# A change to a kernel

A Trainium2 kernel in Tile for eight cores. Each change is traced through the code before it is run; then its result is given, and at the end why.

## The inputs

From the reference program:

~~~python
D_MODEL = 1024
BATCH = 1
SEQ = 1024
DEPTH = 1
HEAD_DIM = 64
N_HEADS = D_MODEL // HEAD_DIM
N_HEADS_SB = N_HEADS // 2
N_HEADS_DIL = N_HEADS - N_HEADS_SB
D_SB = N_HEADS_SB * HEAD_DIM
D_DIL = N_HEADS_DIL * HEAD_DIM
D_IN = 3 * D_SB + 3 * D_DIL
D_FF = 2816
DILATED_PATTERNS = ((128, 1), (512, 4), (2048, 16))
BLOCK = 128
ROPE_THETA = 10000.0
RMS_EPS = 1e-6
HALF_STEP = 0.5
kernel_name = 'hybrid_stickbreak_dilated_macaron'
_drawn_inputs = setup_float32
def setup_float32(seed: int = 0) -> dict:
    key = jax.random.key(0)
    ks = jax.random.split(key, 16)
    def normal(k, shape, scale):
        return jax.random.normal(k, shape, jnp.float32) * scale
    def gain(k, shape):
        return 1.0 + 0.02 * jax.random.normal(k, shape, jnp.float32)
    dm, df = D_MODEL ** -0.5, D_FF ** -0.5
    return {
        'x': normal(ks[0], (BATCH, SEQ, D_MODEL), 1.0),
        'ffn1_norm': gain(ks[1], (DEPTH, D_MODEL)),
        'ffn1_w_gate': normal(ks[2], (DEPTH, D_MODEL, D_FF), dm),
        'ffn1_w_up': normal(ks[3], (DEPTH, D_MODEL, D_FF), dm),
        'ffn1_w_down': normal(ks[4], (DEPTH, D_FF, D_MODEL), df),
        'mix_norm': gain(ks[5], (DEPTH, D_MODEL)),
        'w_in': normal(ks[6], (DEPTH, D_MODEL, D_IN), dm),
        'sb_out_norm': gain(ks[7], (DEPTH, D_SB)),
        'dil_out_norm': gain(ks[8], (DEPTH, D_DIL)),
        'w_out': normal(ks[9], (DEPTH, D_MODEL, D_MODEL), dm),
        'ffn2_norm': gain(ks[10], (DEPTH, D_MODEL)),
        'ffn2_w_gate': normal(ks[11], (DEPTH, D_MODEL, D_FF), dm),
        'ffn2_w_up': normal(ks[12], (DEPTH, D_MODEL, D_FF), dm),
        'ffn2_w_down': normal(ks[13], (DEPTH, D_FF, D_MODEL), df),
        'final_norm': gain(ks[14], (D_MODEL,)),
    }
def setup_float32(seed=0):
    import zlib
    import numpy as np
    out = dict(_drawn_inputs(seed))
    spreads = {}
    factors = {'ffn1_norm': 5.052,
     'sb_out_norm': 5.703,
     'dil_out_norm': 5.956,
     'ffn2_norm': 8.0,
     'final_norm': 2.873}
    for name, (base, spread) in spreads.items():
        noise = np.random.default_rng([zlib.crc32(name.encode()), seed]).standard_normal(out[name].shape)
        drawn = base * np.exp(spread * noise) if base else spread * noise
        out[name] = jnp.asarray(drawn.astype(out[name].dtype))
    for name, factor in factors.items():
        out[name] = (out[name] * factor).astype(out[name].dtype)
    return out
def setup_inputs():
    return {k: jnp.asarray(v).astype(jnp.bfloat16) for k, v in setup_float32(0).items()}
~~~

## The kernel

This version passes the check below. Parts that the changes do not touch are left out, as marked.

~~~python
import numpy as np
import ml_dtypes
import concourse.bass as bass
import concourse.tile as tile
from concourse import mybir
from concourse.libnrt import (
    PhysicalAddress,
    get_dma_mask_from_physical,
    logical_to_physical_core_id,
)
BF = mybir.dt.bfloat16
FP = mybir.dt.float16
F32 = mybir.dt.float32
I32 = mybir.dt.int32
ALU = mybir.AluOpType
ACT = mybir.ActivationFunctionType
AX = mybir.AxisListType
ENG = mybir.EngineType
GROUPS = [list(range(8))]
D, S, EPS = 1024, 1024, 1e-6
NK = 8
NM = 11
def input_shard_spec():
    return {
        "ffn1_w_gate": (None, None, "hbm"),
        "ffn1_w_up": (None, None, "hbm"),
        "ffn1_w_down": (None, "hbm", None),
        "ffn2_w_gate": (None, None, "hbm"),
        "ffn2_w_up": (None, None, "hbm"),
        "ffn2_w_down": (None, "hbm", None),
    }
def _tables():
    half = 32
# ... lines 34 to 65 left out
def _route(arm, to_rank):
    rank = arm.logical % 8
    dst = logical_to_physical_core_id(arm.logical - rank + to_rank(rank), arm.node_id_4)
    mask = get_dma_mask_from_physical(int(arm) % 128, dst)
    return PhysicalAddress.from_phys(dst, node_id=arm.node_id_4), rank, mask
class Flag:
    def __init__(self):
        self.t = None
class Order:
    LAT = {"PE": 0.3, "ACT": 0.2, "DVE": 0.15, "POOL": 0.1}
    WINDOW = 0.3
    AGAIN = {"PE": 0.0, "ACT": 0.1, "DVE": 0.07, "POOL": 0.0}
    def __init__(self, slots):
        self.free = dict.fromkeys(self.LAT, 0.0)
        self.slots = {k: [0.0] * n for k, n in slots.items()}
        self.turn = dict.fromkeys(slots, 0)
        self.held = {k: [] for k in slots}
        self.tasks = []
        self.table = None
        self.now = 0.0
        self.cur = None
        self.filler = None
        self.mode = "F"
    @staticmethod
    def _mode(q):
        return q[3] if len(q) > 3 else "F"
    def spawn(self, gen, prio=5, at=None):
        t = {"g": gen, "r": self.now if at is None else at, "p": prio, "q": None, "end": 0.0}
        t["same"], t["eng"] = t["r"], None
        self.tasks.append(t)
        self._advance(t)
    def _advance(self, t):
        prev, self.cur = self.cur, t
        try:
            t["q"] = t["g"].send(t.pop("choice", None))
        except StopIteration:
            self.tasks.remove(t)
        self.cur = prev
    def set(self, flag, delay=0.0):
        flag.t = self.cur["r"] + delay
    def rel(self, tag):
        k = self.held[tag].pop(0)
        self.slots[tag][k] = self.cur["end"]
    def run(self):
        while self.tasks:
            moved = True
            while moved:
                moved = False
                for t in list(self.tasks):
                    if t not in self.tasks:
                        continue
                    q = t["q"]
                    if q[0] == "wait" and q[1].t is not None:
                        t["r"] = max(t["r"], q[1].t)
                        t["same"] = max(t["same"], q[1].t)
                        self._advance(t)
                        moved = True
            ready = []
            options = [
# ... lines 125 to 128 left out
            for t, q in options:
                rank = t["p"]
                if q[0] == "op":
                    st = max(t["same"] if q[1] == t["eng"] else t["r"], self.free[q[1]])
                    if q[1] == "ACT" and len(q) > 3 and q[3] != self.table:
                        st += 1.3
                    if q[1] == "PE" and self._mode(q) != self.mode:
                        rank += 3
                elif q[0] == "acq":
                    k = self.turn[q[1]]
                    if self.slots[q[1]][k] is None:
# ... lines 140 to 144 left out
            assert ready, [t["q"] for t in self.tasks]
            first = min(ready, key=lambda c: c[0])
            st, _, t, _, q = min(
                (c for c in ready if c[3] == first[3] and c[0] <= first[0] + self.WINDOW),
                key=lambda c: (c[1], c[0]),
            )
            if t["q"][0] == "alt":
                t["choice"] = q[1]
            if q[0] == "acq":
                k = self.turn[q[1]]
                self.slots_free = self.slots[q[1]][k]
# ... lines 156 to 160 left out
            else:
                self.now = st
                if q[1] == "PE" and self.filler:
                    for _ in range(int((st - self.free["PE"] - 0.5) / 0.14)):
                        self.filler()
                e = st + q[2]
                self.free[q[1]] = e
                if q[1] == "PE":
                    if self._mode(q) != self.mode:
                        self.mode = self._mode(q)
                        self.free[q[1]] = e = e + 0.11
                elif len(q) > 3:
                    self.table = q[3]
# ... lines 174 to 177 left out
def kernel(tc: tile.TileContext, ins: dict, outs: list) -> None:
    nc = tc.nc
    with (
        tc.sbuf_pool(name="const", bufs=1) as cp,
        tc.sbuf_pool(name="wts", bufs=1) as wp,
        tc.sbuf_pool(name="act", bufs=1) as ap,
        tc.psum_pool(name="ps", bufs=1) as ps,
    ):
        sh = {}
        for h in range(2):
            sh["rx1", h] = ap.tile([128, 512], BF, name=f"rx1_{h}")
            sh["rx3", h] = ap.tile([128, 512], BF, name=f"rx3_{h}")
            sh["xall", h] = ap.tile([128, 8, NK, 64], BF, name=f"xall_{h}")
            sh["oall", h] = ap.tile([128, 8, 64], BF, name=f"oall_{h}")
            sh["xa", h] = ap.tile([128, 2, NK, 64], BF, name=f"xa_{h}")
        with tc.collective(
            replica_groups=GROUPS, shared_outs=[t[:] for t in sh.values()], sems=14
        ) as cc:
            with tc.manual_schedule(
                engines={ENG.PE, ENG.Activation, ENG.DVE, ENG.Pool}
            ):
                _body(nc, tc, cc, ins, outs[0], cp, wp, ap, ps, sh)
def _body(nc, tc, cc, ins, out, cp, wp, ap, ps, sh):
    th, tb, tcs, tln, tfo = _tables()
    th_d = nc.inline_tensor(th, name="tab_h")
    tb_d = nc.inline_tensor(tb, name="tab_b")
    tcs_d = nc.inline_tensor(tcs, name="tab_cs")
    tln_d = nc.inline_tensor(tln, name="tab_ln")
    tfo_d = nc.inline_tensor(tfo, name="tab_fo")
    names = [(n, h) for n in ("rx1", "ag", "a2a", "x2", "rx3", "y") for h in range(2)]
    names += [("y", 2), ("rx3", 2)]
    sem = dict(zip(names, cc.sems))
    pid = nc.sync.partition_id()
    oth = nc.s_assert_within(pid + 1 - (pid % 2) * 2, 0, 7)
    def hold(d, after):
        tc.add_manual_dep(
            d.ins, after.ins.name,
            mybir.DependencyInfo(mybir.DependencyClass.Sync, mybir.DependencyReason.DATA),
            reason="prefetch behind the exchange",
        )
    class Ffn:
        def __init__(self, pre):
            self.wg = wp.tile([128, NK, NM * 128], BF, name="wg", tag="wg")
            self.wu = wp.tile([128, NK, NM * 128], BF, name="wu", tag="wu")
            self.wd = wp.tile([128, NM, D], BF, name="wd", tag="wd")
            sg = ins[pre + "_w_gate"][0].rearrange("(k p) f -> p k f", p=128)
            su = ins[pre + "_w_up"][0].rearrange("(k p) f -> p k f", p=128)
            sd = ins[pre + "_w_down"][0].rearrange("(m p) d -> p m d", p=128)
            self.src = {"g": (self.wg, sg), "u": (self.wu, su), "d": (self.wd, sd)}
        def load(self, which, a, b, k0=0, k1=NK, eng=nc.sync):
            t, s = self.src[which]
            if which == "d":
                return eng.dma_start(out=t[:, a:b, :], in_=s[:, a:b, :])
            c = slice(a * 128, b * 128)
            return eng.dma_start(out=t[:, k0:k1, c], in_=s[:, k0:k1, c])
    xin = ins["x"][0]
    early = tc.sbuf_pool(name="early", bufs=1)
    pools = [early.__enter__()]
    xt = [pools[-1].tile([128, D], BF, name=f"xt{h}") for h in range(2)]
    def load_x(h):
        nc.sync.dma_start(out=xt[h][0:64, :], in_=xin[bass.ds(pid * 64 + h * 512, 64), :])
        nc.sync.dma_start(out=xt[h][64:128, :], in_=xin[bass.ds(oth * 64 + h * 512, 64), :])
    warm = cp.tile([128, 512], BF, name="warm")
    nc.vector.memset(warm[:], 0.0)
    dummy = cp.tile([128, 1], F32, name="dummy")
    nc.scalar.activation(dummy[:], warm[:, 0:1], ACT.Sqrt)
    f1 = Ffn("ffn1")
    load_x(0)
    tabb = cp.tile([128, 384], BF, name="tabb")
    nc.scalar.dma_start(out=tabb[:], in_=tb_d[:, :])
    ident, perm, blk = tabb[:, 0:128], tabb[:, 128:256], tabb[:, 256:258]
    graw1 = cp.tile([8, 128], BF, name="graw1")
    nc.scalar.dma_start(out=graw1[:], in_=ins["ffn1_norm"][0, :].rearrange("(k p) -> k p", p=128))
    f1.load("g", 0, 2, 0, 4, nc.scalar)
    load_x(1)
    f1.load("g", 0, 2, 4, 8)
    f1.load("u", 0, 2)
    f1.load("g", 2, 4)
    f1.load("u", 2, 4)
    graw = cp.tile([8, 128], BF, name="graw")
    for nm, c0 in (("sb_out_norm", 0), ("dil_out_norm", 64)):
        nc.sync.dma_start(
            out=graw[:, c0 : c0 + 64], in_=ins[nm][0, :].rearrange("(k p) -> k p", p=64)
        )
    for a, b in ((4, 6), (6, 8), (8, 11)):
        f1.load("g", a, b)
        f1.load("u", a, b)
    for a, b in ((0, 4), (4, 8), (8, 11)):
        f1.load("d", a, b)
    xp = []
    for h in range(2):
        t = ap.tile([128, 512], BF, name=f"xp{h}")
        for c in range(2):
            nc.sync.dma_start(
                out=t[64 * c : 64 * c + 64, :],
                in_=xin[bass.ds(pid * 64 + h * 512, 64), c * 512 : c * 512 + 512],
            )
        xp.append(t)
    wide = {}
    def wide_gain(nm, src):
        t = cp.tile([128, 512], BF, name="g_" + nm)
        for c in range(2):
            nc.sync.dma_start(
                out=t[64 * c : 64 * c + 64, :],
                in_=src[c * 512 : c * 512 + 512].unsqueeze(0).to_broadcast([64, 512]),
            )
        wide[nm] = t
    wide_gain("mix", ins["mix_norm"][0])
    fold = cp.tile([128, 128], F32, name="fold")
    nc.sync.dma_start(out=fold[:], in_=tfo_d[:, 0:128])
    win = cp.tile([128, NK, 384], BF, name="win")
    win_src = ins["w_in"][0].rearrange("(k p) f -> p k f", p=128)
    for slot, grp in enumerate((0, 3, 1, 4, 2, 5)):
        nc.sync.dma_start(
            out=win[:, :, slot * 64 : slot * 64 + 64],
            in_=win_src[:, :, bass.ds(pid * 64 + grp * 512, 64)],
        )
    gain = cp.tile([128, 16], F32, name="gain")
    epst = cp.tile([128, 1], F32, name="epst")
    nc.gpsimd.memset(epst[:], EPS)
    nhalf = cp.tile([128, 1], F32, name="nhalf")
    nc.gpsimd.memset(nhalf[:], -0.5)
    qscale = cp.tile([128, 1], F32, name="qscale")
    nc.gpsimd.memset(qscale[0:64, :], 0.125)
    nc.gpsimd.memset(qscale[64:128, :], 1.0)
    first_half = (0, 0)
    SLOTS = dict(g=2, u=2, c=2, o=1, e=1, s=1)
    od = Order(SLOTS | dict(w=4, p=2, pT=2, t=1, raw=2))
    small = ps.tile([128, 512], F32, name="small", tag="e", bufs=1)
    def pst(shape, dtype, name, tag):
        if tag == "s":
            return small[:, 256 : 256 + shape[1]]
        if tag == "e":
            n = int(np.prod(shape[1:])) * (2 if dtype == BF else 4) // 4
            v = small[:, 0:n]
            if dtype == BF:
                v = v.bitcast(BF)
            return v.rearrange("p (a b) -> p a b", a=shape[1]) if len(shape) == 3 else v
        return ps.tile(shape, dtype, name=name, tag=tag, bufs=SLOTS[tag])
    def wt(shape, dtype, name, bufs=1):
        return ap.tile(shape, dtype, name=name, tag=name, bufs=bufs)
    def lt(shape, dtype, name, bufs=1):
        return pools[-1].tile(shape, dtype, name=name, tag=name, bufs=bufs)
    def flags(*names):
        return {(n, h): Flag() for n in names for h in range(2)}
    fl = flags(
        "xT", "hT", "hT2", "rx1", "own1", "xall", "q", "k", "v", "sps", "oall", "xa", "rx3", "own3"
    )
    def op(e, us, table=None):
        return ("op", e, us) if table is None else ("op", e, us, table)
    def wait(f):
        return ("wait", f)
    def acq(tag):
        return ("acq", tag)
    def either(on_act, on_dve):
        return ("alt", (("ACT", on_act), ("DVE", on_dve)))
    def move(eng, dst, src, scale=None):
        if eng == "ACT":
            nc.scalar.activation(dst, src, ACT.Copy, scale=1.0 if scale is None else scale)
        elif scale is None:
            nc.vector.tensor_copy(dst, src)
        else:
            nc.vector.tensor_scalar(dst, src, scale, None, op0=ALU.mult)
    def act(cols):
        return 0.06 + cols * 0.00084
    def rstd(ss, n, name, tag=None):
        y = wt(list(ss.shape), F32, "y" + name)
        v = wt(list(ss.shape), F32, "v" + name)
        yield op("DVE", 0.07)
        nc.vector.tensor_scalar(v[:], ss, EPS, None, op0=ALU.add)
        yield op("POOL", 0.35 + 0.16 * ss.shape[1])
        nc.gpsimd.tensor_tensor(
            y[:], v[:], nhalf[:].to_broadcast(list(ss.shape)), op=ALU.pow
        )
        if tag:
            od.rel(tag)
        return y
    def rstd_act(ss, n, name, tag=None):
        y = wt(list(ss.shape), F32, "y" + name)
        yield op("ACT", 0.2, "sqrt")
        nc.scalar.activation(y[:], ss, ACT.Sqrt, scale=1.0 if tag else 1.0 / n, bias=epst[:])
        if tag:
            od.rel(tag)
        yield op("DVE", 0.07)
        nc.vector.reciprocal(y[:], y[:])
        return y
    def gate_up(f, rhs, hT, a, b, fast, tags, done, prio):
        c = b - a
        yield acq(tags[0])
        pg = pst([128, 4, 128], F32, "pg", tags[0])
        yield acq(tags[1])
        pu = pst([128, 4, 128], F32, "pu", tags[1])
        mid = Flag()
        for w, p in ((f.wg, pg), (f.wu, pu)):
            for m in range(c):
                yield op("PE", 0.53)
                for k in range(NK):
                    nc.tensor.matmul(
# ... lines 376 to 378 left out
            if p is pg:
                od.set(mid)
        full = Flag()
        od.set(full)
        def evict():
            sg = wt([128, 4, 128], F32, "sg", bufs=2)
            yield wait(mid)
            if fast:
                yield op("ACT", act(c * 128), "silu")
                nc.scalar.activation(sg[:, :c, :], pg[:, :c, :], ACT.Silu)
                od.rel(tags[0])
                yield wait(full)
                yield op("DVE", 0.07 + c * 0.1)
                nc.vector.tensor_tensor(hT[:, a:b, :], sg[:, :c, :], pu[:, :c, :], op=ALU.mult)
                od.rel(tags[1])
            else:
                yield op("ACT", act(c * 128), "exp")
# ... lines 396 to 399 left out
                )
                od.rel(tags[0])
                yield wait(full)
                yield op("DVE", 0.07 + c * 0.133)
                nc.vector.tensor_tensor(hT[:, a:b, :], sg[:, :c, :], pu[:, :c, :], op=ALU.mult)
                od.rel(tags[1])
            if done is not None:
                od.set(done)
        od.spawn(evict(), prio, at=mid.t)
    last_down = [None]
    def down(f, hT, own):
        t0 = 0 if own else 64
        yield acq("c")
        po = pst([128, 512], F32, "pdn", "c")
        for m in range(NM):
            yield op("PE", 0.268, "C")
            for c in range(2):
                last_down[0] = nc.tensor.matmul(
                    po[64 * c : 64 * c + 64, :], hT[:, m, t0 : t0 + 64],
                    f.wd[:, m, c * 512 : c * 512 + 512], start=(m == 0), stop=(m == NM - 1),
                )
        return po
    def down_quarters(f, hT, own, a, po):
        t0 = (0 if own else 64) + 32 * a
        for m in range(NM):
            yield op("PE", 0.136, "D")
            for q in range(4):
                last_down[0] = nc.tensor.matmul(
                    po[32 * q : 32 * q + 32, 0:256], hT[:, m, t0 : t0 + 32],
                    f.wd[:, m, q * 256 : q * 256 + 256], start=(m == 0), stop=(m == NM - 1),
                )
    def to_peer(dst, src, sm):
        inc = None
        for arm in tc.SwitchCoreId([ENG.Pool], n=128):
            pa, rank, mask = _route(arm, lambda r: r ^ 1)
            cc.remote_dma(
                dst, src, remote_sem=sm, pid=pa.pnc, routing_id=pa.rid, dma_engine_mask=mask
            )
            inc = mask.bit_count()
        cc.wait_inc(sm, inc, acquire=[dst])
    def send_partner(po, rx, sm, factor, flag):
        tx = wt([128, 512], BF, "tx")
        eng = yield either(act(512), 0.6)
        move(eng, tx[:], po[:], factor)
        od.rel("c")
        yield op("POOL", 1.0)
        to_peer(rx[:], tx[:], sm)
        od.set(flag, 1.0)
    def norm_of(x, name, by_act=False):
        ss = wt([128, 1], F32, "ss" + name)
        junk = wt([128, 512], BF, "junk")
        yield op("ACT", act(512) + 0.1)
        nc.scalar.activation(junk[:], x[:], ACT.Square, accum_out=ss[:])
        yield acq("s")
        pf = pst([128, 1], F32, "pf", "s")
        yield op("PE", 0.15)
        nc.tensor.matmul(pf[:], fold[:], ss[:], start=True, stop=True)
        return (yield from (rstd_act if by_act else rstd)(pf[:], D, name, "s"))
    def transposed(x, r, dst, g):
        xn = []
        for b in range(2):
            cols = slice(256 * b, 256 * b + 256)
            xn.append(wt([128, 256], BF, f"xn{b}"))
            yield op("DVE", 0.33)
            nc.vector.scalar_tensor_tensor(
                xn[b][:], x[:, cols], r[:], g[:, cols], op0=ALU.mult, op1=ALU.mult
            )
        yield acq("e")
        pt = pst([128, 4, 128], BF, "ptx", "e")
        for b in range(2):
            yield op("PE", 0.13)
            for c in range(2):
                nc.tensor.transpose(
                    pt[:, 2 * b + c, :], xn[b][:, c * 128 : c * 128 + 128], ident
                )
        to = dst.rearrange("p (H c) t -> p c H t", H=2)
        src = pt[:].rearrange("p c (H t) -> p c H t", H=2)
        other = Flag()
        def second():
            yield op("DVE", 0.2)
            nc.vector.tensor_copy(to[:, 2:4], src[:, 2:4])
            od.set(other)
        od.spawn(second(), -8, at=od.cur["r"])
        yield op("ACT", act(256))
        nc.scalar.copy(to[:, 0:2], src[:, 0:2])
        yield wait(other)
        od.rel("e")
    def keep_warm():
        nc.tensor.matmul(small[:, 264:512], warm[:, 0:128], warm[:, 0:248], start=True, stop=True)
    for i in range(44):
        keep_warm()
    def gains_in(src, c0, n):
        yield acq("e")
        gp = pst([128, 32], BF, "gp", "e")
        yield op("PE", 0.1)
        nc.tensor.transpose(gp[:, :n], src[:], ident[:n, :n])
        yield op("DVE", 0.1)
        nc.vector.tensor_copy(gain[:, c0 : c0 + n], gp[:, :n])
        od.rel("e")
    xT = [lt([128, NK, 128], BF, f"xT{h}") for h in range(2)]
    def first_norm(h):
        ss = wt([128, 2], F32, f"ss0{h}")
        s1 = wt([128, 1], F32, f"s10{h}")
        junk = wt([128, 512], BF, "junk")
        junkv = lt([128, 512], BF, "junkv", bufs=2)
        sq = Flag()
        def on_act():
            yield op("ACT", act(512) + 0.1)
            nc.scalar.activation(junk[:], xt[h][:, 0:512], ACT.Square, accum_out=ss[:, 0:1])
            od.set(sq)
        od.spawn(on_act(), h)
        yield op("DVE", 0.6)
        nc.vector.scalar_tensor_tensor(
            junkv[:], xt[h][:, 512:], 1.0, xt[h][:, 512:], op0=ALU.mult, op1=ALU.mult,
            accum_out=ss[:, 1:2],
        )
        yield wait(sq)
        yield op("DVE", 0.07)
        nc.vector.tensor_tensor(s1[:], ss[:, 0:1], ss[:, 1:2], op=ALU.add)
        r = yield from rstd_act(s1[:], D, f"a{h}")
        xn = lt([128, D], BF, "xn0", bufs=2)
        def half(c, done):
            cols = slice(512 * c, 512 * c + 512)
            yield op("DVE", 0.27)
            nc.vector.tensor_scalar(xn[:, cols], xt[h][:, cols], r[:], None, op0=ALU.mult)
            yield acq("c")
            pt = pst([128, 4, 128], BF, "pt0", "c")
            yield op("PE", 0.27)
            for k in range(4):
                nc.tensor.transpose(
                    pt[:, k, :], xn[:, (4 * c + k) * 128 : (4 * c + k + 1) * 128], ident
                )
            if c == 0:
                yield op("DVE", 0.6)
                nc.vector.tensor_tensor(
                    xT[h][:, 0:4, :], pt[:],
                    gain[:, 0:4].unsqueeze(2).to_broadcast([128, 4, 128]), op=ALU.mult,
                )
            else:
                yield op("ACT", 1.0)
                for k in range(4):
                    nc.scalar.activation(
                        xT[h][:, 4 + k, :], pt[:, k, :], ACT.Copy, scale=gain[:, 4 + k : 5 + k]
                    )
            od.rel("c")
            od.set(done)
        od.spawn(half(1, fl["xT", h]), h, at=od.cur["r"])
        yield from half(0, Flag())
    hT = [wt([128, NM, 128], BF, f"hT{h}") for h in range(2)]
    xr = [wt([128, 512], F32, f"xr_{h}") for h in range(2)]
    xnT = [wt([128, NK, 64], BF, f"xnT{h}") for h in range(2)]
    def finish_residual(h, po, src, rx, fac):
        base = wt([128, 512], F32, "base")
        yield op("DVE", 0.6)
        nc.vector.tensor_tensor(base[:], src[:], rx[:], op=ALU.add)
        yield op("DVE", 0.6)
        nc.vector.scalar_tensor_tensor(
            xr[h][:], po[:], fac, base[:], op0=ALU.mult, op1=ALU.add
        )
        od.rel("c")
    def first_chain(h, po):
        yield wait(fl["rx1", h])
        yield from finish_residual(h, po, xp[h], sh["rx1", h], 0.5)
        r = yield from norm_of(xr[h], f"m{h}")
        yield from transposed(xr[h], r, xnT[h][:], wide["mix"])
        yield op("POOL", 4.0)
        cc.remote_dma_broadcast_einops(
            sh["xall", h][:], xnT[h][:], remote_sem=sem["ag", h], repeat="R p k t -> S p R k t"
        )
        cc.wait_inc(sem["ag", h], 16, acquire=[sh["xall", h][:]])
        od.set(fl["xall", h], 1.0)
    late = {}
    def late_tables():
        tabh = cp.tile([128, 512], FP, name="tabh")
        ds = [nc.sync.dma_start(out=tabh[:], in_=th_d[:, :])]
        cs = cp.tile([128, 2 * S], BF, name="cs")
        ds.append(nc.sync.dma_start(out=cs[:], in_=tcs_d[:, :]))
        lnc = cp.tile([128, S], F32, name="lnc")
        ds.append(nc.sync.dma_start(out=lnc[:], in_=tln_d[:, :]))
        for d in ds:
            hold(d, last_down[0])
        late.update(tabh=tabh, cs=cs, lnc=lnc)
    def ffn1():
        def G(h, a, b, done=None):
            yield from gate_up(
                f1, lambda k: xT[h][:, k, :], hT[h], a, b, True, "gu", done, 4
            )
        def D(h):
            po = yield from down(f1, hT[h], False)
            od.spawn(send_partner(po, sh["rx1", h], sem["rx1", h], 0.5, fl["rx1", h]), -10,
                     at=od.cur["r"])
            po = yield from down(f1, hT[h], True)
            od.set(fl["own1", h])
            od.spawn(first_chain(h, po), -10, at=od.cur["r"])
        yield wait(fl["xT", 0])
        yield from G(0, 0, 2)
        yield wait(fl["xT", 1])
        yield from G(1, 0, 2)
        yield from G(0, 2, 4)
        yield from G(1, 2, 4)
        yield from G(0, 4, 8)
        yield from G(1, 4, 8)
        yield from G(0, 8, 11, fl["hT", 0])
        yield wait(fl["hT", 0])
        yield from D(0)
        late_tables()
        yield from G(1, 8, 11, fl["hT", 1])
        yield wait(fl["hT", 1])
        yield from D(1)
    f2 = None
    qT, kT, v, raw = [], [], [], {}
    mixer = tc.sbuf_pool(name="mixer", bufs=1)
    def open_mixer():
        early.__exit__(None, None, None)
        pools.append(mixer.__enter__())
        qT.extend(lt([128, 512], BF, f"qT{h}") for h in range(2))
        kT.extend(lt([128, S], BF, f"kT{b}") for b in range(2))
        nc.gpsimd.memset(kT[0][64:128, :], 0.0)
        v.append(lt([128, 8, 128], BF, "v"))
    todo = []
    def prefetch_start():
        nonlocal f2
        f2 = Ffn("ffn2")
        wout = cp.tile([128, NK, D], BF, name="wout")
        wo = ins["w_out"][0].rearrange("(h r p) d -> r h p d", h=2, p=64)
        late["wout"] = wout
        cuts = ((0, 2), (2, 4), (4, 6), (6, 8), (8, 11))
        todo.extend((q,) for q in range(8))
        todo.extend((w, a, b, k, k + 4) for a, b in cuts for w in "gu" for k in (0, 4))
        todo.extend(("d", a, a + 1) for a in range(NM))
        late["wo"] = wo
    def prefetch(n, after):
        after = [after] * 3
        for _ in range(min(n, len(todo))):
            piece = todo.pop(0)
            if len(piece) > 1:
                d = f2.load(*piece)
            else:
                d = nc.sync.dma_start(
                    out=late["wout"][:, piece[0], :], in_=late["wo"][piece[0]]
                )
            hold(d, after[0])
            after = after[1:] + [d]
    def load_fgain():
        wide_gain("final", ins["final_norm"])
    def preload():
        yield op("ACT", 0.1, "sp")
        nc.scalar.activation(dummy[:], epst[:], ACT.Softplus)
    scaled = Flag()
    def scale_wout():
        for q in range(8):
            w = late["wout"][:, q, :]
            if q % 2:
                yield op("DVE", 0.36)
                nc.vector.tensor_scalar(w, w, gain[:, 8 + q : 9 + q], None, op0=ALU.mult)
            else:
                yield op("POOL", 1.0)
                nc.gpsimd.tensor_scalar(w, w, gain[:, 8 + q : 9 + q], None, op0=ALU.mult)
        od.set(scaled)
    def rope(h, which, p, tag):
        yield acq("raw")
        r_ = lt([128, 512], BF, "raw", bufs=2)
        if which == 0:
            eng = yield either(act(512), 0.6)
            move(eng, r_[:], p[:], qscale[:])
        else:
# ... lines 666 to 668 left out
            move(eng, kT[0][0:64, h * 512 : h * 512 + 512], r_[0:64, :])
        od.rel(tag)
        yield acq("c")
        p = pst([128, 512], F32, "prp", "c")
        yield op("PE", 0.27)
        nc.tensor.matmul(p[:], perm, r_[:], start=True, stop=True)
        yield acq("t")
        t1 = lt([128, 512], BF, "t1")
        t2 = lt([128, 512], BF, "t2")
        cs = late["cs"]
        yield op("DVE", 0.34)
        nc.vector.tensor_tensor(t1[:], r_[:], cs[:, h * 512 : h * 512 + 512], op=ALU.mult)
        od.rel("raw")
        yield op("DVE", 0.6)
        nc.vector.tensor_tensor(
            t2[:], p[:], cs[:, S + h * 512 : S + h * 512 + 512], op=ALU.mult
        )
        od.rel("c")
        if which == 0:
            yield op("DVE", 0.34)
            nc.vector.tensor_tensor(qT[h][:], t1[:], t2[:], op=ALU.add)
        else:
# ... lines 691 to 693 left out
            )
        od.rel("t")
        od.set(fl["qk"[which], h])
    def v_rows(h, p, tag):
        vT = lt([128, 512], BF, "vT", bufs=2)
        eng = yield either(act(512), 0.6)
        move(eng, vT[:], p[:])
        od.rel(tag)
        yield acq("e")
        pt = pst([128, 4, 128], BF, "pvt", "e")
        yield op("PE", 0.27)
        for t in range(4):
            nc.tensor.transpose(pt[:, t, :], vT[:, t * 128 : t * 128 + 128], ident)
        eng = yield either(act(512), 0.34)
        move(eng, v[0][:, 4 * h : 4 * h + 4, :], pt[:])
        od.rel("e")
        od.set(fl["v", h])
    def qkv(h):
        yield wait(fl["xall", h])
        yield wait(fl["own1", 1])
        for which in range(3):
            tag = "ggu"[which] if h == 0 else "c"
            yield acq(tag)
            if h == 0 and which == 0:
                open_mixer()
            p = pst([128, 512], F32, "pqk", tag)
            first = None
            for k in range(NK):
                yield op("PE", 0.263)
                mm = nc.tensor.matmul(
                    p[:], win[:, k, 128 * which : 128 * which + 128], sh["xall", h][:, :, k, :],
                    start=(k == 0), stop=(k == NK - 1),
                )
                first = first or mm
            if which == 0:
                if h == 0:
                    od.filler = keep_warm
                    od.spawn(preload(), 9, at=od.cur["r"])
                    prefetch_start()
                    prefetch(8, first)
                    wide_gain("ffn2", ins["ffn2_norm"][0])
                    prefetch(2, first)
                    od.spawn(scale_wout(), 0, at=od.cur["r"] + 5)
                else:
                    prefetch(len(todo), first)
                    load_fgain()
            od.spawn(rope(h, which, p, tag) if which < 2 else v_rows(h, p, tag), first_half[h] - 2, at=od.cur["r"])
    def sb_z(h, i, rows):
        o = max(0, 128 * i - 512 * h)
        pz = pst([128, 512], F32, "pz", "u")
        nc.tensor.matmul(
            pz[:, o:], kT[0][0:rows, 128 * i : 128 * i + 128], qT[h][0:rows, o:],
            start=True, stop=True,
        )
        return pz, o
    def sb_mask(h, i, pz, o):
        if i >= 4 * h:
            nc.tensor.matmul(
                pz[:, o : o + 128], late["tabh"][:, 256:384], late["tabh"][:, 384:512],
                start=False, stop=False, skip_group_check=True,
            )
    sp, run, zms, pTs, ws = {}, {}, {}, {}, {}
# ... lines 756 to 759 left out
    read = {j: Flag() for j in range(4)}
    fz = [Flag() for _ in range(8)]
    fp = [Flag() for _ in range(8)]
    def softplus(h, i, pz, o):
        t = lt([128, 512], FP, f"sp{i}")
        sp[h, i] = t
        yield op("ACT", act(512 - o), "sp")
        nc.scalar.activation(t[:, o:], pz[:, o:], ACT.Softplus)
        od.rel("u")
        od.set(fs[h, i])
        if i == 0:
            od.set(fl["sps", h])
    def runs(h):
        last = 4 * h + 3
        od.set(fr[h, last])
        for i in range(last - 1, -1, -1):
# ... lines 776 to 793 left out
            od.set(fr[h, i])
    def dl_max(h, j, piece, pd, c0, c1):
        if piece == 0:
            zms[j] = (
# ... lines 798 to 847 left out
    def dl_row(h, j):
        yield wait(fl["sps", h])
        yield wait(fz[j])
        yield acq("p")
        n = 128 * (j + 1)
        zm, _, mm = zms[j]
# ... lines 854 to 878 left out
    def sb_rows(h):
        yield wait(fl["sps", h])
        for i in range(4 * h + 4):
            yield wait(fr[h, i])
# ... lines 883 to 903 left out
    def sb_exp(h, i, pz, o):
        w = lt([128, 512], BF, "w", bufs=4)
        yield op("ACT", act(512 - o), "exp")
        nc.scalar.activation(w[:, o:], pz[:, o:], ACT.Exp)
        od.rel("u")
        ws[h, i] = (w, o)
        od.set(fw[h, i])
    def values(h):
# ... lines 912 to 942 left out
        other = Flag()
        def second():
            eng = yield either(act(256), 0.34)
            move(eng, oT[:, 256:], po[:, 256:])
            od.set(other)
        od.spawn(second(), -9, at=od.cur["r"])
        eng = yield either(act(256), 0.34)
        move(eng, oT[:, 0:256], po[:, 0:256])
        yield wait(other)
        od.rel("o")
        yield op("POOL", 1.2)
# ... lines 954 to 956 left out
        )
        cc.wait_inc(sem["a2a", h], 16, acquire=[sh["oall", h][:]])
        od.set(fl["oall", h], 1.2)
    def out_proj(h):
        yield wait(fl["oall", h])
        oall, xa = sh["oall", h], sh["xa", h]
        sq = wt([128, 8, 64], BF, "sq")
# ... lines 964 to 987 left out
        for q in range(8):
            yield op("PE", 0.268, "Q")
            for b in range(2):
                rows = slice(64 * b, 64 * b + 64)
                for c in range(2):
                    nc.tensor.matmul(
                        pw[b][64 * c : 64 * c + 64, :], oall[rows, q, :],
                        late["wout"][rows, q, c * 512 : c * 512 + 512], start=(q == 0),
                        stop=(q == 7),
                    )
        yield wait(ready)
        for b in range(2):
# ... lines 1000 to 1002 left out
            )
            od.rel("co"[b])
        r = yield from norm_of(xr[h], "f")
        yield from transposed(xr[h], r, xa[:, 0], wide["ffn2"])
        yield op("POOL", 1.0)
        to_peer(xa[:, 1], xa[:, 0], sem["x2", h])
        od.set(fl["xa", h], 1.0)
    yalls = [sh["xall", h][:].rearrange("p r k t -> p r (k t)") for h in range(2)]
    yo = xp
    quarters = {}
    based = [Flag() for _ in range(2)]
    quarter_in = [Flag() for _ in range(2)]
    def send_quarter(a, po):
        cols = slice(256 * a, 256 * a + 256)
        tx = lt([128, 512], BF, "raw", bufs=2)[:, 0:256]
        yield op("ACT", act(256))
        nc.scalar.activation(tx, po[:, 0:256], ACT.Copy, scale=0.25)
        od.rel("c")
        yield op("POOL", 1.0)
        to_peer(sh["rx3", 1][:, cols], tx, sem["rx3", 1 + a])
        od.set(quarter_in[a], 1.0)
    def prepare_quarters():
        yield wait(fl["xa", 1])
        yield op("ACT", 0.01)
        x2 = lt([128, 1024], F32, "zm3")
        for a in range(2):
            for q in range(4):
                r0 = 64 * (q // 2) + 32 * a
                nc.sync.dma_start(
                    out=x2[32 * q : 32 * q + 32, 256 * a : 256 * a + 256],
                    in_=xr[1][r0 : r0 + 32, 256 * (q % 2) : 256 * (q % 2) + 256],
                )
        g = cp.tile([128, 512], BF, name="g_quarters", tag="g_ffn2")
        for q in range(4):
            nc.sync.dma_start(
                out=g[32 * q : 32 * q + 32, 0:256],
                in_=ins["final_norm"][q * 256 : q * 256 + 256]
# ... lines 1040 to 1042 left out
        f4 = cp.tile([128, 128], F32, name="fold_quarters", tag="g_mix")
        nc.sync.dma_start(out=f4[:], in_=tfo_d[:, 128:256])
        quarters.update(x2=x2, g=g, fold=f4)
        base = wt([128, 512], F32, "base")
        quarters["base"] = base
        for a in range(2):
            cols = slice(256 * a, 256 * a + 256)
            yield wait(quarter_in[a])
            yield op("DVE", 0.33)
            nc.vector.tensor_tensor(base[:, cols], x2[:, cols], sh["rx3", 1][:, cols], op=ALU.add)
            od.set(based[a])
    def final_quarters(a, po):
# ... lines 1055 to 1060 left out
        )
        od.rel("c")
        ss = wt([128, 1], F32, f"ssq{a}")
        junk = wt([128, 512], BF, "junk")
        yield op("ACT", act(256) + 0.1)
        nc.scalar.activation(junk[:, 0:256], x3, ACT.Square, accum_out=ss[:])
        yield acq("s")
        pf = pst([128, 1], F32, "pf", "s")
        yield op("PE", 0.15)
        nc.tensor.matmul(pf[:], quarters["fold"][:], ss[:], start=True, stop=True)
        r = yield from rstd_act(pf[:], D, f"q{a}", "s")
        yield op("DVE", 0.33)
# ... lines 1073 to 1077 left out
        for q in range(4):
            if a == 1 and q % 2:
                yield op("ACT", 0.1)
            (nc.sync, nc.scalar if a == 1 else nc.sync)[q % 2].dma_start(
                out=out[0, 512:1024, q * 256 : q * 256 + 256].rearrange(
                    "(r a t) f -> a t r f", a=2, t=32
# ... lines 1084 to 1086 left out
    def to_first(h, cols, sm):
        yall = yalls[h]
        for arm in tc.SwitchCoreId([ENG.Pool], n=128):
            pa, rank, mask = _route(arm, lambda r: 0)
            cc.remote_dma(
                yall[:, rank, cols], yo[h][:, cols], remote_sem=sm, pid=pa.pnc, routing_id=pa.rid,
                dma_engine_mask=mask,
            )
# ... lines 1095 to 1103 left out
    def final(h, po):
        yield wait(fl["rx3", h])
        yield from finish_residual(h, po, xr[h], sh["rx3", h], 0.25)
        r = yield from norm_of(xr[h], "y")
        yield op("DVE", 0.6)
# ... lines 1109 to 1113 left out
        for c in range(2):
            nc.sync.dma_start(
                out=out[0, h * 512 : h * 512 + 512, c * 512 : c * 512 + 512].rearrange(
                    "(r t) f -> t r f", t=64
                ),
                in_=yalls[h][64 * c : 64 * c + 64, :, :],
            )
    def ffn2():
        tags = {0: "gg", 1: "gu"}
        for h in range(2):
            yield wait(fl["xa", h])
            od.filler = None
            for a, b in ((0, 4), (4, 8), (8, 11)):
                yield from gate_up(
                    f2, lambda k: sh["xa", h][:, :, k, :], hT[h], a, b, False, tags[h],
                    fl["hT2", h] if b == NM else None, 4,
                )
            if h == 1:
                yield op("ACT", 0.05, "sqrt")
                nc.scalar.activation(dummy[:], epst[:], ACT.Sqrt)
            yield wait(fl["hT2", h])
            if h == 0:
                po = yield from down(f2, hT[h], False)
                od.spawn(send_partner(po, sh["rx3", h], sem["rx3", h], 0.25, fl["rx3", h]), 0,
                         at=od.cur["r"])
                po = yield from down(f2, hT[h], True)
                od.spawn(final(h, po), 0, at=od.cur["r"])
                continue
            for own in (False, True):
                for a in range(2):
                    yield acq("c")
                    po = pst([128, 512], F32, "pdn", "c")
                    yield from down_quarters(f2, hT[h], own, a, po)
                    od.spawn((final_quarters if own else send_quarter)(a, po), -9,
                             at=od.cur["r"])
    od.table = "sqrt"
    od.free.update(PE=7.0, ACT=4.0, DVE=2.0)
    od.spawn(gains_in(graw1, 0, 8), 0, at=4.0)
    od.spawn(gains_in(graw, 8, 8), 0, at=22.0)
    od.spawn(first_norm(0), 0, at=5.1)
    od.spawn(first_norm(1), 1, at=6.3)
    od.spawn(ffn1(), 4)
    for h in range(2):
        od.spawn(qkv(h), first_half[h] + 1)
        od.spawn(scores(h), first_half[h])
        od.spawn(out_proj(h), -9)
    od.spawn(ffn2(), 6)
    od.spawn(prepare_quarters(), 0)
    od.run()
    mixer.__exit__(None, None, None)
~~~

## The check

Each version is built for the chip and then run in the instruction-level simulator with its race detector on. The run must end, and the outputs must be finite and agree with the reference within bounds. A version can fail by a data race, a semaphore race, a deadlock, NaN or inf, wrong values, a read of memory that it has not written, or a refusal by the build. The simulator fills memory that was never written with NaN and refuses most reads of bytes that still belong to an earlier tile. Tile gives a tile its slot at its first write; tiles of one tag take their slots in the order in which the code first writes them, while other ready work may be reordered; a deadlock over slots is found when the kernel is built.

## Change 1, to the kernel above

~~~diff
--- before.py
+++ after.py
@@ -208,7 +208,11 @@
     names += [("y", 2), ("rx3", 2)]
     sem = dict(zip(names, cc.sems))
     pid = nc.sync.partition_id()
-    oth = nc.s_assert_within(pid + 1 - (pid % 2) * 2, 0, 7)
+    pid_act = nc.scalar.partition_id()
+    oth = nc.s_assert_within(
+        pid_act + 1 - (pid_act % 2) * 2, 0, 7,
+        skip_runtime_bounds_check_because="the other index of a pair of indices below 8",
+    )
     def hold(d, after):
         tc.add_manual_dep(
             d.ins, after.ins.name,
@@ -236,11 +240,10 @@
     xt = [pools[-1].tile([128, D], BF, name=f"xt{h}") for h in range(2)]
     def load_x(h):
         nc.sync.dma_start(out=xt[h][0:64, :], in_=xin[bass.ds(pid * 64 + h * 512, 64), :])
-        nc.sync.dma_start(out=xt[h][64:128, :], in_=xin[bass.ds(oth * 64 + h * 512, 64), :])
+        nc.scalar.dma_start(out=xt[h][64:128, :], in_=xin[bass.ds(oth * 64 + h * 512, 64), :])
     warm = cp.tile([128, 512], BF, name="warm")
     nc.vector.memset(warm[:], 0.0)
     dummy = cp.tile([128, 1], F32, name="dummy")
-    nc.scalar.activation(dummy[:], warm[:, 0:1], ACT.Sqrt)
     f1 = Ffn("ffn1")
     load_x(0)
     tabb = cp.tile([128, 384], BF, name="tabb")
@@ -248,9 +251,9 @@
     ident, perm, blk = tabb[:, 0:128], tabb[:, 128:256], tabb[:, 256:258]
     graw1 = cp.tile([8, 128], BF, name="graw1")
     nc.scalar.dma_start(out=graw1[:], in_=ins["ffn1_norm"][0, :].rearrange("(k p) -> k p", p=128))
-    f1.load("g", 0, 2, 0, 4, nc.scalar)
     load_x(1)
-    f1.load("g", 0, 2, 4, 8)
+    nc.scalar.activation(dummy[:], warm[:, 0:1], ACT.Sqrt)
+    f1.load("g", 0, 2)
     f1.load("u", 0, 2)
     f1.load("g", 2, 4)
     f1.load("u", 2, 4)
@@ -321,7 +324,7 @@
     def flags(*names):
         return {(n, h): Flag() for n in names for h in range(2)}
     fl = flags(
-        "xT", "hT", "hT2", "rx1", "own1", "xall", "q", "k", "v", "sps", "oall", "xa", "rx3", "own3"
+        "xT", "xT0", "hT", "hT2", "rx1", "own1", "xall", "q", "k", "v", "sps", "oall", "xa", "rx3", "own3"
     )
     def op(e, us, table=None):
         return ("op", e, us) if table is None else ("op", e, us, table)
@@ -486,16 +489,23 @@
         od.rel("e")
     def keep_warm():
         nc.tensor.matmul(small[:, 264:512], warm[:, 0:128], warm[:, 0:248], start=True, stop=True)
-    for i in range(44):
+    for i in range(28):
         keep_warm()
-    def gains_in(src, c0, n):
-        yield acq("e")
+    def gains_in(src, c0, n, first=False):
+        if not first:
+            yield acq("e")
         gp = pst([128, 32], BF, "gp", "e")
         yield op("PE", 0.1)
         nc.tensor.transpose(gp[:, :n], src[:], ident[:n, :n])
         yield op("DVE", 0.1)
         nc.vector.tensor_copy(gain[:, c0 : c0 + n], gp[:, :n])
-        od.rel("e")
+        if not first:
+            od.rel("e")
+    for g in (gains_in(graw1, 0, 8, True),):
+        for _ in g:
+            pass
+    for i in range(8):
+        keep_warm()
     xT = [lt([128, NK, 128], BF, f"xT{h}") for h in range(2)]
     def first_norm(h):
         ss = wt([128, 2], F32, f"ss0{h}")
@@ -507,7 +517,7 @@
             yield op("ACT", act(512) + 0.1)
             nc.scalar.activation(junk[:], xt[h][:, 0:512], ACT.Square, accum_out=ss[:, 0:1])
             od.set(sq)
-        od.spawn(on_act(), h)
+        od.spawn(on_act(), 9 * h)
         yield op("DVE", 0.6)
         nc.vector.scalar_tensor_tensor(
             junkv[:], xt[h][:, 512:], 1.0, xt[h][:, 512:], op0=ALU.mult, op1=ALU.mult,
@@ -544,7 +554,7 @@
             od.rel("c")
             od.set(done)
         od.spawn(half(1, fl["xT", h]), h, at=od.cur["r"])
-        yield from half(0, Flag())
+        yield from half(0, fl["xT0", h])
     hT = [wt([128, NM, 128], BF, f"hT{h}") for h in range(2)]
     xr = [wt([128, 512], F32, f"xr_{h}") for h in range(2)]
     xnT = [wt([128, NK, 64], BF, f"xnT{h}") for h in range(2)]
@@ -592,8 +602,10 @@
             od.set(fl["own1", h])
             od.spawn(first_chain(h, po), -10, at=od.cur["r"])
         yield wait(fl["xT", 0])
+        yield wait(fl["xT0", 0])
         yield from G(0, 0, 2)
         yield wait(fl["xT", 1])
+        yield wait(fl["xT0", 1])
         yield from G(1, 0, 2)
         yield from G(0, 2, 4)
         yield from G(1, 2, 4)
@@ -1147,11 +1159,10 @@
                     od.spawn((final_quarters if own else send_quarter)(a, po), -9,
                              at=od.cur["r"])
     od.table = "sqrt"
-    od.free.update(PE=7.0, ACT=4.0, DVE=2.0)
-    od.spawn(gains_in(graw1, 0, 8), 0, at=4.0)
+    od.free.update(PE=6.4, ACT=4.0, DVE=2.0)
     od.spawn(gains_in(graw, 8, 8), 0, at=22.0)
-    od.spawn(first_norm(0), 0, at=5.1)
-    od.spawn(first_norm(1), 1, at=6.3)
+    od.spawn(first_norm(0), 0, at=4.4)
+    od.spawn(first_norm(1), 8, at=5.6)
     od.spawn(ffn1(), 4)
     for h in range(2):
         od.spawn(qkv(h), first_half[h] + 1)
~~~

### Trace

1. The diff, hunk by hunk.
 - `oth` is now built from `pid_act = nc.scalar.partition_id()`, with a reason for skipping the runtime bounds check.
 - `load_x`: the second 64 rows of `xt[h]` move from `nc.sync` to `nc.scalar`.
 - The dummy `ACT.Sqrt` moves after `load_x(1)`.
 - `f1.load("g", 0, 2, 0, 4, nc.scalar)` and its `4, 8` partner become one `f1.load("g", 0, 2)` on sync.
 - `"xT0"` joins `flags`.
 - 44 `keep_warm` calls become 28, then an eager `gains_in(graw1, 0, 8, True)`, then 8 more. The bank is that of `small`.
 - Priorities: `on_act` gets `9 * h`, `first_norm(1)` gets 8. Start times change, and PE becomes free at 6.4.
 - `half(0, ...)` sets `fl["xT0", h]`, and `ffn1` waits for it.
 - The spawned `gains_in(graw1, ...)` is gone.

2. Is the value `oth` used on the engine that owns it? It derives only from `pid_act`, and its printed use is `nc.scalar.dma_start(out=xt[h][64:128, :], in_=xin[bass.ds(oth * 64 + h * 512, 64), :])`. The first half still uses `pid` on sync. Values: pid 0 gives 0+1-0 = 1; pid 5 gives 5+1-2 = 4; pid 7 gives 7+1-2 = 6. All lie in 0..7. The largest row end is 7*64 + 512 + 64 = 1024, equal to the 1024 rows of `xin`, so skipping the check hides no bad address. The Trainium skill's DMA page allows plain DMAs from SP or ACT. Whether an unprinted line also uses `oth` on another engine is not shown.

3. Is all of `xt[h]` written before its readers? Partitions 0–63 come from sync, 64–127 from scalar. `first_norm` reads `xt[h][:, 0:512]` and `xt[h][:, 512:]`, spanning both writes. The same page says that DMAs from different issuers complete in no order, so a reader needs both completion waits. Tile records both writers of the tile and puts a wait for each on the reader, so issue order does not matter.

4. ACT's own stream at the start: x rows (h=0), `tabb`, `graw1`, x rows (h=1), then the dummy Sqrt. None of the DMAs waits for a compute result, because the sources are inputs or inline tables and the destinations are fresh. The Sqrt reads `warm[:, 0:1]`, written by `nc.vector.memset(warm[:], 0.0)` above it in the code. `dummy` has no printed reader. Nothing waits in a circle here.

5. Is gate column block 0..2 fully loaded? With defaults `k0=0, k1=NK`, `t[:, 0:8, 0:256]` receives `s[:, 0:8, 0:256]`, exactly the union of the two removed halves. The form matches the neighbouring `f1.load("u", 0, 2)`. No k-slice is lost.

6. The eager generator. `for _ in g: pass` resumes it to the end; the yielded tuples are ignored, and with `first` true neither `acq("e")` nor `od.rel("e")` runs. The held list for "e" therefore stays balanced: no pop from an empty list, no slot kept. Inside, `pst([128, 32], BF, "gp", "e")` gives n = 32*2//4 = 16, so `small[:, 0:16]` viewed as 32 bf16 columns; the transpose fills 8, an even contiguous run starting on a word, which the PSUM page says lands at its own addresses. `small`, `ident`, `graw1` and `gain` are all bound above that point, and the operands are those of the removed spawn.

7. Can the surrounding warm matmuls collide with it? They write `small[:, 264:512]`, the same 2 KiB bank as columns 0..15. PE order is 28 warm, transpose, 8 warm; DVE reads `gp[:, :8]` between. A PE write beside a DVE read on that bank would be a PSUM collision by the skill's PSUM page. Both accesses are to one tile, `small`, and Tile orders any same-bank pair of two engines in one tensor; warm matmul 29 waits for the copy. The copy waits for the transpose, which waits for the `tabb` and `graw1` DMAs. DVE holds only the memset before it, so there is no cycle. The `start=True` of a warm matmul clears bits, not data, and nothing accumulates across it.

8. Is `gain[:, 0:8]` written before use? The copy is now traced before `od.run()`, hence before `gain[:, 0:4]` and the `scale=gain[:, 4 + k : 5 + k]` readers in `half`. Columns 8..15 still come from the spawn at 22.0, unchanged.

9. Priorities: can a matmul of `G` be traced before `xT` is written? For h=1, `half(1)` has priority 1 and `half(0)` inherits 8, below ffn1's 4. So `half(0)`'s DVE or PE work can fall behind `G(0, 0, 2)`, and `fl["xT", 1]`, set only by `half(1)`, may come first. Without more, `G(1, 0, 2)` could read unwritten `xT[1][:, 0:4, :]`. The added `yield wait(fl["xT0", 1])` closes it: that flag is set by `od.set(done)` after the DVE multiply into `xT[h][:, 0:4, :]` is issued. For h=0 the matching wait stands before `G(0, 0, 2)`. `flags` creates both keys.

10. Can the new waits or low priorities hang the generator scheduler? When ffn1 waits on `xT0[1]`, its PE work stops, leaving `half(0)` of h=1 runnable. Its "c" slot comes from two: h=0's two halves release after their reads, and no `down` asks for "c" before all of h=0's G calls. `on_act` for h=1 at 9 can be delayed by other ACT work such as h=0's own `on_act` at 0, which is finite. Parts of `run` are left out, yet the printed pick always takes some ready task.

11. Slots under the altered order. `rel("c")` pops the oldest held entry, so if h=0 `half(1)` releases first, h=1 may acquire while `half(0)`'s read is untraced. Even if Tile made that h=1 transpose wait for the late DVE read, that read needs earlier PE transposes, the copy into `gain[:, 0:4]` and the DVE work written before it, none of which is likely to need that h=1 transpose, so likely no circle forms. `junk` has one slot, written by ACT in queue order and never read; `junkv` and `xn0` have two slots for two users; `ss0{h}` and `s10{h}` are separate per h.

12. Weighing. No fault survives. The riskiest new accesses are the read of `xT[1][:, 0:4, :]` after the lowered priority, closed by `yield wait(fl["xT0", 1])`, and the eager transpose in the warm bank, closed by Tile's same-bank ordering within `small`. The remaining doubt is the builder's handling of the Activation-side index and its keyword. The forecast is that the version passes.

Verdict before the run: it passes the check (chance of passing: 87 in 100).

### Result

The version passed the check.

## Why change 1 passed

A near version read memory that it had not written, or went out of bounds:

~~~text
concourse.bass_interp.WorkerFailure: Worker process crashed during simulation: 1 (exit code 1), 2 (exit code 1), 3 (exit code 1), 4 (exit code 1), 5 (exit code 1), 6 (exit code 1), 7 (exit code 1), 8 (exit code 1)
Worker 1 raised RuntimeError: Attempt to read data for sbuf tensor xT1_227 (id: 36) accessed memory that's uninitialized
(The other workers' errors are in this exception's `raised`, and on stderr.)
~~~

From that version to this one:

~~~diff
--- before.py
+++ after.py
@@ -325,5 +325,5 @@
         return {(n, h): Flag() for n in names for h in range(2)}
     fl = flags(
-        "xT", "hT", "hT2", "rx1", "own1", "xall", "q", "k", "v", "sps", "oall", "xa", "rx3", "own3"
+        "xT", "xT0", "hT", "hT2", "rx1", "own1", "xall", "q", "k", "v", "sps", "oall", "xa", "rx3", "own3"
     )
     def op(e, us, table=None):
@@ -555,5 +555,5 @@
             od.set(done)
         od.spawn(half(1, fl["xT", h]), h, at=od.cur["r"])
-        yield from half(0, Flag())
+        yield from half(0, fl["xT0", h])
     hT = [wt([128, NM, 128], BF, f"hT{h}") for h in range(2)]
     xr = [wt([128, 512], F32, f"xr_{h}") for h in range(2)]
@@ -603,6 +603,8 @@
             od.spawn(first_chain(h, po), -10, at=od.cur["r"])
         yield wait(fl["xT", 0])
+        yield wait(fl["xT0", 0])
         yield from G(0, 0, 2)
         yield wait(fl["xT", 1])
+        yield wait(fl["xT0", 1])
         yield from G(1, 0, 2)
         yield from G(0, 2, 4)
~~~

The weak place is `first_norm(1)`, now spawned at priority 8. Its own generator runs `half(0, ...)`, which writes `xT[1][:, 0:4, :]`; the spawned `half(1, ...)` at priority `h` = 1 writes columns 4 to 7 and alone sets `fl["xT", 1]`. `ffn1` has priority 4, so it can be served before the priority-8 half. The generators fix the order in which instructions are written, and under Tile a read written before its producer gets no dependency on it.

`yield wait(fl["xT0", 1])` before `yield from G(1, 0, 2)` closes this, because `half` reaches `od.set(done)` only after emitting the `nc.vector.tensor_tensor` into `xT[h][:, 0:4, :]`.

The near version passes an unused `Flag()` to `half(0, ...)` and has only the `fl["xT", h]` waits. Its message, "sbuf tensor xT1_227 ... accessed memory that's uninitialized", names the tile `xT1`. The message does not name the reader; likely it is a gate matmul of `G(1, 0, 2)` taking `xT[h][:, k, :]` with k below 4. The rule comes from the code's scheduler and from the check, which refuses a read of unwritten memory.

On a chip. No chip run of this version is shown, and a pass in the simulator leaves that open.

The trace in hindsight. Step 9 decided it: it found the unwritten `xT[1][:, 0:4, :]` and the added wait that closes it. The near version's message confirms the hazard for h=1; for h=0, where `first_norm(0)` keeps priority 0, no failure was shown: the near version lacks that wait too, and its printed message names only `xT1`. The pass settles for the build and simulator the doubts about the Activation-side index and its keyword, and about the eager transpose in the bank of `small`. Step 10 leaned on the partly unprinted `run`. Steps 3 and 7 rested on Tile's dependency tracking.

To carry over. When a change lowers the priority of one of two generators that fill a tile, check that a flag set after each part's write is waited for before the first reader is emitted, since one half's flag does not cover the other.
